# A change to a kernel

A Trainium2 kernel in Tile for eight cores. Each change is traced through the code before it is run; then its result is given, and at the end why.

## The inputs

From the reference program:

~~~python
D_MODEL = 1024
BATCH = 1
SEQ = 256
DEPTH = 1
DEC_BATCH = 1
DEC_SEQ = 1024
PAST_LEN = 128
N_ATT_HEADS = 16
N_KV_GROUPS = 4
ATT_HEAD_DIM = D_MODEL // N_ATT_HEADS
ATT_WIDTH = N_ATT_HEADS * ATT_HEAD_DIM
KV_WIDTH = N_KV_GROUPS * ATT_HEAD_DIM
WINDOW = 128
BLOCK = 128
N_MLSTM_HEADS = 4
MLSTM_WIDTH = D_MODEL
MLSTM_HEAD_DIM = MLSTM_WIDTH // N_MLSTM_HEADS
CHUNK = 128
FORGET_BIAS = 3.0
D_FF = 2816
CONV_WIDTH = 3
EPS = 1e-6
SPLIT_SIZES = (ATT_WIDTH, KV_WIDTH, KV_WIDTH,
               MLSTM_WIDTH, MLSTM_WIDTH, MLSTM_WIDTH, MLSTM_WIDTH,
               2 * N_MLSTM_HEADS, 2 * N_MLSTM_HEADS, 2 * D_MODEL)
IN_WIDTH = int(sum(SPLIT_SIZES))
SPLIT_POINTS = tuple(int(c) for c in np.cumsum(SPLIT_SIZES)[:-1])
kernel_name = "hybrid_bidir_mlstm_swa_encoder"
F32 = jnp.float32
_drawn_inputs = setup_float32
def setup_float32(seed: int = 0) -> dict:
    key = jax.random.key(0)
    ks = jax.random.split(key, 20)
    nrm = lambda k, shape, s: jax.random.normal(k, shape, F32) * s
    gain = lambda k, n: 1.0 + nrm(k, (DEPTH, n), 0.05)
    return {
        "x_prompt": nrm(ks[0], (BATCH, SEQ, D_MODEL), 1.0),
        "x_sample": nrm(ks[1], (DEC_BATCH, DEC_SEQ, D_MODEL), 1.0),
        "pre_mix_norm": gain(ks[2], D_MODEL),
        "w_in": nrm(ks[3], (DEPTH, D_MODEL, IN_WIDTH), D_MODEL ** -0.5),
        "b_in": nrm(ks[4], (DEPTH, IN_WIDTH), 0.02),
        "attn_sink": nrm(ks[5], (DEPTH, N_ATT_HEADS), 0.5),
        "mlstm_norm": gain(ks[6], MLSTM_WIDTH),
        "w_att_branch": nrm(ks[7], (DEPTH, ATT_WIDTH, D_MODEL), ATT_WIDTH ** -0.5),
        "w_mlstm_branch": nrm(ks[8], (DEPTH, MLSTM_WIDTH, D_MODEL), MLSTM_WIDTH ** -0.5),
        "w_out": nrm(ks[9], (DEPTH, D_MODEL, D_MODEL), D_MODEL ** -0.5),
        "post_mix_norm": gain(ks[10], D_MODEL),
        "pre_ffn_norm": gain(ks[11], D_MODEL),
        "w_ffn_up": nrm(ks[12], (DEPTH, D_MODEL, 2 * D_FF), D_MODEL ** -0.5),
        "ffn_conv_w": nrm(ks[13], (DEPTH, CONV_WIDTH, D_FF), CONV_WIDTH ** -0.5),
        "ffn_conv_b": nrm(ks[14], (DEPTH, D_FF), 0.02),
        "w_ffn_down": nrm(ks[15], (DEPTH, D_FF, D_MODEL), D_FF ** -0.5),
        "post_ffn_norm": gain(ks[16], D_MODEL),
    }
def setup_float32(seed=0):
    import zlib
    import numpy as np
    out = dict(_drawn_inputs(seed))
    spreads = {}
    factors = {'attn_sink': 7.523, 'ffn_conv_b': 4.97}
    for name, (base, spread) in spreads.items():
        noise = np.random.default_rng([zlib.crc32(name.encode()), seed]).standard_normal(out[name].shape)
        drawn = base * np.exp(spread * noise) if base else spread * noise
        out[name] = __import__('jax').numpy.asarray(drawn.astype(out[name].dtype))
    for name, factor in factors.items():
        out[name] = (out[name] * factor).astype(out[name].dtype)
    return out
def setup_inputs():
    return {k: jnp.asarray(v).astype(jnp.bfloat16) for k, v in setup_float32(0).items()}
~~~

## The kernel

This version passes the check below. Parts that the changes do not touch are left out, as marked.

~~~python
import numpy as np
import ml_dtypes
import concourse.bass as bass
from concourse import mybir
from concourse.replica_groups import get_hbm_peer
BF = mybir.dt.bfloat16
F32 = mybir.dt.float32
ACTF = mybir.ActivationFunctionType
ALU = mybir.AluOpType
AX = mybir.AxisListType
EPS = 1e-6
BIG = 1e30
D, FF = 1024, 2816
O_AQ, O_AK, O_AV, O_MQ, O_MK, O_MV, O_MO, O_IF, O_G = 0, 1024, 1280, 1536, 2560, 3584, 4608, 5632, 5648
def input_shard_spec():
    return {}
def _consts():
    p = np.arange(128)
    eye = np.eye(128)
    ij = np.concatenate([eye, eye[:, ::-1]], axis=1).astype(ml_dtypes.bfloat16)
    dist = np.full((128, 4, 128), BIG)
    q, k = p[:, None], p[None, :]
# ... lines 23 to 44 left out
def kernel(tc, ins, outs):
    from contextlib import ExitStack
    nc = tc.nc
    G8 = [list(range(8))]
    pid = nc.partition_id()
    a = pid % 2
    b = pid // 2
    W = {k: ins[k] for k in ins}
    xp, xs = W["x_prompt"][0], W["x_sample"][0]
    w_in, b_in = W["w_in"][0], W["b_in"][0]
    ij_np, cb_np, oh_np, tab_np = _consts()
    ij_d = nc.inline_tensor(ij_np, name="ij_c")
    cb_d = nc.inline_tensor(cb_np, name="cb_c")
    oh_d = nc.inline_tensor(oh_np, name="oh_c")
    tab_d = nc.inline_tensor(tab_np, name="tab_c")
    gdram = [nc.dram_tensor(f"gath{h}", [8, 82, 1024], BF) for h in range(2)]
    with ExitStack() as es:
        pool = es.enter_context(tc.sbuf_pool(name="pool", bufs=1))
        wk = es.enter_context(tc.sbuf_pool(name="wk", bufs=2))
        ring1 = es.enter_context(tc.sbuf_pool(name="ring1", bufs=5))
        esP, esA, esM = ExitStack(), ExitStack(), ExitStack()
        ps = esP.enter_context(tc.psum_pool(name="ps", bufs=1))
        pa = esA.enter_context(tc.sbuf_pool(name="pa", bufs=1, reuse_waits="tile"))
        def T(shape, dt=BF, name=None):
            return pool.tile(shape, dt, name=name)
        def TA(shape, dt=BF, name=None):
            return pa.tile(shape, dt, name=name)
        def pmm():
            return ps.tile([128, 512], F32, name="mm", tag="mm", bufs=2)
        def psc():
            return ps.tile([128, 512], F32, name="sc", tag="sc", bufs=2)
        def ptr():
            return ps.tile([128, 1024], BF, name="tr", tag="tr", bufs=2)
        def pacc():
            return ps.tile([128, 512], F32, name="acc", tag="acc", bufs=2)
        def mm(out, pairs):
            n = len(pairs)
            for i, (l, r) in enumerate(pairs):
                nc.tensor.matmul(out, lhsT=l, rhs=r, start=(i == 0), stop=(i == n - 1))
        def wch(ring=None):
            return (ring or ring1).tile([128, 8, 1024], BF, name="wch", tag="wch")
        r_att = T([128, 384], BF, "r_att")
        r_k = T([128, 1280], BF, "r_k")
        r_v = T([128, 5 * 257], BF, "r_v")
        r_g = T([128, 16], F32, "r_g")
        yrA = T([128, 8, 168], BF, "yrA")
        yrM = T([128, 8, 168], BF, "yrM")
        def wslice(off, mul, n):
            return w_in[:, bass.ds(off + b * mul, n)].rearrange("(k p) c -> p k c", p=128)
        def kp(ap):
            return ap.rearrange("(k p) c -> p k c", p=128)
        wX, wA, wB = wch(), wch(), wch()
        xt = [wX[:, i, :] for i in range(5)]
        wbc = T([128, 1024], BF, "wbc")
        perm = T([128, 128], BF, "perm")
        nc.sync.dma_start(out=xt[0], in_=xp[bass.ds(a * 128, 128), :])
        nc.sync.dma_start(out=wbc[:], in_=W["pre_mix_norm"][0:1, :].to_broadcast([128, 1024]))
        nc.sync.dma_start(out=perm[:], in_=ij_d[:, bass.ds(a * 128, 128)])
        nc.scalar.dma_start(out=wA[:, :, 0:256], in_=wslice(O_MV, 256, 256))
        nc.scalar.dma_start(out=wA[:, :, 256:320], in_=wslice(O_AV, 64, 64))
        nc.scalar.dma_start(out=wA[:, :, 320:336], in_=kp(w_in[:, O_IF:O_IF + 16]))
        for i in range(4):
            nc.sync.dma_start(out=xt[1 + i], in_=xs[bass.ds((a * (7 - 2 * i) + i) * 128, 128), :])
        brow = T([1, 592], BF, "brow")
        for off, mul, n, c0 in ((O_MV, 256, 256, 0), (O_AV, 64, 64, 256), (O_MO, 256, 256, 336)):
            nc.sync.dma_start(out=brow[0:1, c0:c0 + n], in_=b_in[bass.ds(off + b * mul, n)].unsqueeze(0))
        nc.sync.dma_start(out=brow[0:1, 320:336], in_=b_in[O_IF:O_IF + 16].unsqueeze(0))
        nc.sync.dma_start(out=wA[:, :, 336:400], in_=wslice(O_AK, 64, 64))
        nc.sync.dma_start(out=wA[:, :, 464:720], in_=wslice(O_AQ, 256, 256))
        prow = T([9, 128], BF, "prow")
        for off, r0 in ((O_AQ, 0), (O_MQ, 2), (O_MK, 4)):
            nc.sync.dma_start(out=prow[r0:r0 + 2, :], in_=b_in[bass.ds(off + b * 256, 256)].rearrange("(j p) -> j p", p=128))
        nc.sync.dma_start(out=prow[6:7, 0:64], in_=b_in[bass.ds(O_AK + b * 64, 64)].unsqueeze(0))
        nc.sync.dma_start(out=prow[6:7, 64:128], in_=b_in[bass.ds(O_AK + b * 64, 64)].unsqueeze(0))
        nc.sync.dma_start(out=prow[7:9, :], in_=W["mlstm_norm"][0, bass.ds(b * 256, 256)].rearrange("(j p) -> j p", p=128))
        nc.sync.dma_start(out=wB[:, :, 0:256], in_=wslice(O_MK, 256, 256))
        cb = TA([128, 1024], BF, "cb")
        nc.gpsimd.dma_start(out=cb[:], in_=cb_d[:])
        ij = T([128, 256], BF, "ij")
        nc.gpsimd.dma_start(out=ij[:], in_=ij_d[:])
        tab = T([128, 8], F32, "tab")
        nc.sync.dma_start(out=tab[:], in_=tab_d[bass.ds(pid, 1), :].to_broadcast([128, 8]))
        sink16 = T([128, 4], BF, "sink16")
        nc.sync.dma_start(out=sink16[:], in_=W["attn_sink"][0:1, bass.ds(b * 4, 4)].to_broadcast([128, 4]))
        nc.sync.dma_start(out=wB[:, :, 256:512], in_=wslice(O_MQ, 256, 256))
        nc.sync.dma_start(out=wA[:, :, 720:976], in_=wslice(O_MO, 256, 256))
        ohb = TA([5, 640], BF, "ohb")
        nc.sync.dma_start(out=ohb[:], in_=oh_d[:])
        xo = [wX[:, 5 + h, :] for h in range(2)]
        S = pid
        S7 = 7 - S
        nc.sync.dma_start(out=xo[0][0:1, :], in_=xp[bass.ds((S * 16 + 255) % 256, 1), :])
        nc.sync.dma_start(out=xo[0][1:18, :], in_=xp[bass.ds(S * 16, 17), :])
        nc.sync.dma_start(out=xo[0][18:19, :], in_=xs[bass.ds((S * 64 + 1023) % 1024, 1), :])
        nc.sync.dma_start(out=xo[0][19:84, :], in_=xs[bass.ds(S * 64, 65), :])
        nc.sync.dma_start(out=xo[1][0:65, :], in_=xs[bass.ds(S7 * 64 + 511, 65), :])
        nc.sync.dma_start(out=xo[1][65:66, :], in_=xs[bass.ds((S7 * 64 + 576) % 1024, 1), :])
        nc.sync.dma_start(out=xo[1][66:83, :], in_=xp[bass.ds(S7 * 16 + 127, 17), :])
        nc.sync.dma_start(out=xo[1][83:84, :], in_=xp[bass.ds((S7 * 16 + 144) % 256, 1), :])
        pst = wX[:, 7, 0:128]
        r0 = 0
        for ap, n in ((b_in[O_G:O_G + 2048], 16), (W["post_mix_norm"][0], 8), (W["pre_ffn_norm"][0], 8), (W["post_ffn_norm"][0], 8),
                      (W["ffn_conv_w"][0].rearrange("t c -> (t c)"), 66), (W["ffn_conv_b"][0], 22)):
            nc.sync.dma_start(out=pst[r0:r0 + n, :], in_=ap.rearrange("(j p) -> j p", p=128))
            r0 += n
        onesb = T([128, 128], BF, "onesb")
        nc.vector.memset(onesb[:], 1.0)
        half_c = T([128, 1], F32, "half_c")
        nc.vector.memset(half_c[:], -0.5)
        epsc = T([128, 1], F32, "epsc")
        nc.vector.memset(epsc[:], EPS)
        ones_f = TA([128, 128], F32, "ones_f")
        nc.vector.memset(ones_f[:], 1.0)
        ysA = TA([128, 8, 168], BF, "ysA")
        ysM = TA([128, 8, 168], BF, "ysM")
        nc.vector.memset(ysA[:], 0.0)
        nc.vector.memset(ysM[:], 0.0)
        I_b = ij[:, 0:128]
        J_b = ij[:, 128:256]
        dist = cb[:, 0:512]
        mskU, mskD = cb[:, 768:896], cb[:, 896:1024]
        mL, m7 = tab[:, 4:5], tab[:, 5:6]
        hT = TA([128, 8, 640], BF, "hT")
        ss = T([128, 8], F32, "ss")
        v = TA([128, 5, 257], BF, "v")
        av = TA([128, 5, 64], BF, "av")
        gall = T([128, 5, 16], F32, "gall")
        nc.vector.memset(v[:, :, 256:257], 1.0)
        def rms_rows(x, np_, col, out):
            junk = wk.tile([128, 1024], BF, name="junk", tag="junk", bufs=1)
            nc.scalar.activation(junk[0:np_, :], x, ACTF.Square, accum_out=ss[0:np_, col:col + 1])
            st = wk.tile([128, 2], F32, name="st", tag="st")
            nc.gpsimd.tensor_scalar(st[0:np_, 0:1], ss[0:np_, col:col + 1], 1.0 / D, EPS, op0=ALU.mult, op1=ALU.add)
            nc.gpsimd.tensor_tensor(st[0:np_, 1:2], st[0:np_, 0:1], half_c[0:np_, :], op=ALU.pow)
            nc.vector.scalar_tensor_tensor(out, x, st[0:np_, 1:2], wbc[0:np_, :], op0=ALU.mult, op1=ALU.mult)
        def t_norm(i):
            h = wk.tile([128, 1024], BF, name="h", tag="h")
            rms_rows(xt[i], 128, i, h[:])
            pt = ptr()
            for k in range(8):
                nc.tensor.transpose(pt[:, k * 128:(k + 1) * 128], h[:, k * 128:(k + 1) * 128], perm[:])
            p3 = pt[:].rearrange("p (k t) -> p k t", k=8)
            nc.scalar.copy(hT[:, 0:4, i * 128:(i + 1) * 128], p3[:, 0:4, :])
            nc.vector.tensor_copy(hT[:, 4:8, i * 128:(i + 1) * 128], p3[:, 4:8, :])
        def t_tok(i):
            pg = pmm()
            mm(pg[:, 0:336], [(hT[:, k, i * 128:(i + 1) * 128], wA[:, k, 0:336]) for k in range(8)] + [(onesb[0:1, :], brow[0:1, 0:336])])
            nc.vector.tensor_copy(v[:, i, 0:256], pg[:, 0:256])
            nc.scalar.copy(av[:, i, :], pg[:, 256:320])
            nc.scalar.copy(gall[:, i, :], pg[:, 320:336])
# ... lines 195 to 206 left out
        mnorm = bcol[:, 7:9]
        nc.gpsimd.tensor_copy(wA[:, :, 400:464], wA[:, :, 336:400])
        nsink = T([128, 4], F32, "nsink")
        nc.gpsimd.tensor_scalar(nsink[:], sink16[:], -1.0, None, op0=ALU.mult)
        Dh = TA([128, 4, 512], F32, "Dh")
        for r in range(4):
            nc.gpsimd.tensor_scalar(Dh[:, r, :], dist, tab[:, r:r + 1], None, op0=ALU.mult)
        cf = TA([128, 512], F32, "cf")
        nc.gpsimd.tensor_copy(cf[:, 0:256], cb[:, 512:768])
        nc.gpsimd.tensor_copy(cf[:, 256:512], ij[:])
        triU, triD, I_f, J_f = cf[:, 0:128], cf[:, 128:256], cf[:, 256:384], cf[:, 384:512]
        def proj1(dst, w, c, scale, bc, c0):
            pg = pmm()
            mm(pg[:, 0:320], [(w[:, k, c:c + 128], hT[:, k, c0:c0 + 320]) for k in range(8)])
            nc.scalar.activation(dst[:, c0:c0 + 320], pg[:, 0:320], ACTF.Identity, bias=bcol[:, bc:bc + 1], scale=scale)
        kT = TA([128, 2, 640], BF, "kT")
        akT = TA([128, 640], BF, "akT")
        aqT = TA([128, 2, 640], BF, "aqT")
        mqT = TA([128, 2, 640], BF, "mqT")
        og = TA([128, 5, 256], BF, "og")
        for c0 in (0, 320):
            proj1(akT[:], wA, 336, 1.0, 6, c0)
        s_att = TA([128, 384], BF, "s_att")
        nc.gpsimd.tensor_copy(s_att[:, 0:128], akT[:, 0:128])
        nc.gpsimd.tensor_copy(s_att[:, 128:256], akT[:, 512:640])
        nc.gpsimd.tensor_copy(s_att[:, 256:320], av[:, 0, :])
        nc.gpsimd.tensor_copy(s_att[:, 320:384], av[:, 4, :])
        oR = [None, None]
        cc = es.enter_context(tc.collective(
            replica_groups=G8,
            shared_outs=[r_att[:], r_k[:], r_v[:], r_g[:], yrA[:], yrM[:], gdram[0][:], gdram[1][:]],
            sems=7))
        def pair_send(sem, sends):
            for arm in tc.SwitchCoreId([mybir.EngineType.Pool], n=128):
                pr = get_hbm_peer(arm.pa)
                to = dict(pid=pr.peer_pid, routing_id=pr.peer_routing_id, dma_engine_mask=pr.peer_dma_mask)
                for dst, src in sends:
                    cc.remote_dma(dst, src, remote_sem=cc.sems[sem], **to)
            cc.wait_inc(cc.sems[sem], 16 * len(sends), acquire=[d for d, _ in sends])
        for j in range(2):
            for c0 in (0, 320):
                proj1(aqT[:, j, :], wA, 464 + 128 * j, -0.125, j, c0)
        def chunk(src3, ring=None):
            t = wch(ring)
            nc.sync.dma_start(out=t[:], in_=src3)
            return t
# ... lines 253 to 259 left out
        def f_mo(i):
            pg = pmm()
            mm(pg[:, 0:256], [(hT[:, k, i * 128:(i + 1) * 128], wA[:, k, 720:976]) for k in range(8)] + [(onesb[0:1, :], brow[0:1, 336:592])])
            th = wk.tile([128, 256], F32, name="oth", tag="oth")
            nc.scalar.activation(th[:], pg[:, 0:256], ACTF.Tanh, scale=0.5)
            nc.gpsimd.tensor_scalar(og[:, i, :], th[:], 0.5, 0.5, op0=ALU.mult, op1=ALU.add)
        def f_own(h):
            idm = I_b[0:84, 0:84] if h == 0 else J_b[0:84, 44:128]
            hh = wk.tile([128, 1024], BF, name="hh", tag="h")
            rms_rows(xo[h][0:84, :], 84, 5 + h, hh[0:84, :])
            for src, dst in ((xo[h], xTo), (hh, hTo)):
                pt = ptr()
                for k in range(8):
                    nc.tensor.transpose(pt[:, k * 84:(k + 1) * 84], src[0:84, k * 128:(k + 1) * 128], idm)
                nc.vector.tensor_copy(dst[:, :, h * 84:(h + 1) * 84], pt[:, 0:672].rearrange("p (k t) -> p k t", k=8))
            for c in (h * 84, h * 84 + 18):
                nc.gpsimd.tensor_scalar(xTo[:, :, c:c + 1], xTo[:, :, c:c + 1], mL, None, op0=ALU.mult)
        def f_pst():
            pt = ptr()
            nc.tensor.transpose(pt[:, 0:128], pst, I_b)
            nc.vector.tensor_copy(pcol[:], pt[:, 0:128])
            nc.gpsimd.tensor_scalar(bgh[:], pcol[:, 0:16], 0.5, None, op0=ALU.mult)
        def f_gate(m):
            pg = pmm()
            w = wg[m // 8]
            mm(pg[:, 0:168], [(w[:, k, (m % 8) * 128:(m % 8 + 1) * 128], hTo[:, k, :]) for k in range(8)])
            th = wk.tile([128, 168], BF, name="gth", tag="gth")
            nc.scalar.activation(th[:], pg[:, 0:168], ACTF.Tanh, scale=0.5, bias=bgh[:, m:m + 1])
            nc.gpsimd.tensor_scalar(gt[:, m, :], th[:], 0.5, 0.5, op0=ALU.mult, op1=ALU.add)
        def ymov(yr, kt, h0, h1):
            bb, j = kt // 2, kt % 2
            return yr[:, 2 * bb + h0:2 * bb + h1, j * 84:(j + 1) * 84]
        def f_wa(m):
            pg = pmm()
            mm(pg[:, 0:168].rearrange("p (a c) -> p a c", a=2), [(wa[:, k, m * 128:(m + 1) * 128], ymov(yrA, k, 0, 2)) for k in range(8)])
            nc.vector.tensor_tensor(mA[:, m, :], pg[:, 0:168], gt[:, m, :], op=ALU.mult)
        gsel = T([128, 4, 5], F32, "gsel")
# ... lines 297 to 309 left out
        def g0():
            for c, e in enumerate((a * 4 + b, (1 - a) * 4 + b, a * 4 + b + 8, (1 - a) * 4 + b + 8)):
                nc.vector.tensor_copy(gsel[:, c, :].unsqueeze(2), gall[:, :, bass.ds(e, 1)])
            nc.vector.tensor_scalar(fx[:, 0, :], gsel[:, 2:4, :].rearrange("p c i -> p (c i)"), 3.0, None, op0=ALU.add)
            nc.scalar.activation(fx[:, 1, :], fx[:, 0, :], ACTF.Abs)
            nc.scalar.activation(fx[:, 2, :], fx[:, 1, :], ACTF.Exp, scale=-1.0)
            nc.scalar.activation(fx[:, 3, :], fx[:, 2, :], ACTF.Ln, bias=1.0)
            nc.vector.scalar_tensor_tensor(lf[:], fx[:, 0, :], 0.0, fx[:, 3, :], op0=ALU.min, op1=ALU.subtract)
        def g1():
            pg = pacc()
            nc.tensor.matmul(pg[:, 0:5], lhsT=triU, rhs=lf[:, 0:5], start=True, stop=True)
            nc.tensor.matmul(pg[:, 5:10], lhsT=triD, rhs=lf[:, 5:10], start=True, stop=True)
            nc.tensor.matmul(pg[:, 16:26], lhsT=ones_f[:], rhs=lf[:], start=True, stop=True)
            nc.vector.tensor_copy(tot[:], pg[:, 16:26])
            nc.vector.memset(pre[:], 0.0)
            for i in (2, 3, 4):
                nc.gpsimd.tensor_tensor(pre[:, i:i + 1], pre[:, i - 1:i], tot[:, i - 1:i], op=ALU.add)
            for i in (3, 2, 1):
                nc.vector.tensor_tensor(pre[:, 5 + i:6 + i], pre[:, 6 + i:7 + i], tot[:, 6 + i:7 + i], op=ALU.add)
            nc.vector.tensor_tensor(Bc[:], pg[:, 0:10], pre[:], op=ALU.add)
            nc.vector.tensor_tensor(u[:], gsel[:, 0:2, :].rearrange("p c i -> p (c i)"), Bc[:], op=ALU.subtract)
        def g2():
            pu = pacc()
            nc.tensor.transpose(pu[0:5, 0:128], u[:, 0:5], I_f)
            nc.tensor.transpose(pu[0:5, 128:256], u[:, 5:10], J_f)
            nc.vector.tensor_copy(ur[0:5, :], pu[0:5, 0:256])
            for d in range(2):
                nc.vector.tensor_tensor_scan(scn[0:5, d * 128:(d + 1) * 128], ur[0:5, d * 128:(d + 1) * 128], ur[0:5, d * 128:(d + 1) * 128],
                                             -BIG, op0=ALU.max, op1=ALU.max)
                nc.vector.tensor_scalar(dg[0:5, d * 5:d * 5 + 5], I_f[0:5, 0:5], scn[0:5, d * 128 + 127:d * 128 + 128], None, op0=ALU.mult)
            nc.vector.tensor_copy(scd[0:5, ::-1], scn[0:5, 128:256])
        def g3():
            pb = pacc()
            nc.tensor.matmul(pb[:, 0:10], lhsT=ones_f[0:5, :], rhs=dg[0:5, :], start=True, stop=True)
            nc.tensor.matmul(pb[:, 10:15], lhsT=scn[0:5, 0:128], rhs=I_b[0:5, 0:5], start=True, stop=True)
            nc.tensor.matmul(pb[:, 15:20], lhsT=scd[0:5, :], rhs=I_b[0:5, 0:5], start=True, stop=True)
            nc.vector.tensor_copy(bm[:], pb[:, 0:20])
            nc.vector.memset(cu[:], 0.0)
# ... lines 348 to 355 left out
        def f_kx():
            pair_send(1, [(r_k[:], kT[:].rearrange("p j t -> p (j t)")), (r_v[:], v[:].rearrange("p i e -> p (i e)"))])
        def f_gx():
            pair_send(2, [(r_g[:], sg[:])])
# ... lines 360 to 362 left out
        F = fillers.append
        def fk(j, c0):
            return lambda: proj1(kT[:, j, :], wB, 128 * j, 0.0625, 4 + j, c0)
        def fq(j, c0):
            return lambda: proj1(mqT[:, j, :], wB, 256 + 128 * j, 1.0, 2 + j, c0)
# ... lines 368 to 376 left out
        def fill(n):
            for _ in range(n):
                if fillers:
                    fillers.pop(0)()
        pm = esM.enter_context(tc.sbuf_pool(name="pm", bufs=2, reuse_waits="tile"))
        def pm1(shape, dt=BF, name=None):
            return pm.tile(shape, dt, name=name, bufs=1)
        def kb(i0, i1):
            return akT[:, i0 * 128:i1 * 128]
        def avs(i0, i1):
            return [av[:, i, :] for i in range(i0, i1)]
        def segs_of(i):
            if i == 0:
                return [(kb(0, 1), avs(0, 1), 1, 2), (r_att[:, 0:128], [r_att[:, 256:320]], 3, 4)]
            if i == 1:
                return [(kb(1, 3), avs(1, 3), 1, 3)]
            if i < 4:
                return [(kb(i - 1, i + 2), avs(i - 1, i + 2), 0, 3)]
            return [(kb(3, 5), avs(3, 5), 0, 2), (r_att[:, 128:256], [r_att[:, 320:384]], 3, 4)]
        def to_send(ys, yo, i, scale):
            pt = ptr()
            for j in range(2):
# ... lines 399 to 422 left out
        def at_s(p):
            i, rp = order[p // 2], p % 2
            if rp == 0:
                blk[i] = dict(nm=pm.tile([128, 4], F32, name="anm", tag="anm", bufs=3), sm=pm.tile([128, 16], F32, name="asm", tag="asm", bufs=3))
            B = blk[i]
            B[rp] = pm.tile([128, 2, 384], BF, name="P", tag="P", bufs=3)
            for rr in range(2):
# ... lines 430 to 432 left out
                sS = pm.tile([128, 384], F32, name="sS", tag="sS", bufs=3)
# ... lines 434 to 451 left out
        def at_t(p):
            i, rp = order[p // 2], p % 2
            B = blk[i]
            nb = sum(len(x[1]) for x in segs_of(i))
            pT = ptr()
            for rr in range(2):
                for j in range(nb):
                    nc.tensor.transpose(pT[:, (rr * nb + j) * 128:(rr * nb + j + 1) * 128], B[rp][:, rr, j * 128:(j + 1) * 128], I_b)
            PT = pm.tile([128, 768], BF, name="PT", tag="PT", bufs=3)
            nc.vector.tensor_copy(PT[:, 0:2 * nb * 128], pT[:, 0:2 * nb * 128])
            B[rp] = PT
        def at_v(p):
            i, rp = order[p // 2], p % 2
            B = blk[i]
# ... lines 466 to 472 left out
            if rp == 1:
# ... lines 474 to 476 left out
                yo = pm.tile([128, 256], BF, name="yo", tag="yo")
# ... lines 478 to 495 left out
        incA = cc.remote_dma_broadcast_einops(yrA[:], ysA[:], remote_sem=cc.sems[3], rearrange="R p S f -> S p R f")
        cc.wait_inc(cc.sems[3], incA, acquire=[yrA[:]])
        while fillers and len(fillers) > 16:
            fill(1)
# ... lines 500 to 538 left out
        def scores(ksrc, n0, n1):
            pS = psc()
            mm(pS[:, 0:n1 - n0], [(ksrc(j), mqT[:, j, n0:n1]) for j in range(2)])
            return pS
# ... lines 543 to 545 left out
        rk = r_k[:].rearrange("p (j t) -> p j t", j=2)
        rv = r_v[:].rearrange("p (i e) -> p i e", i=5)
        def expw():
            return pm.tile([128, 512], BF, name="ew", tag="ew", bufs=3)
        def own_tile(jb):
            n0, n1 = (0, 128) if jb == 0 else (128, 640)
            pS = scores(lambda j: kT[:, j, jb * 128:(jb + 1) * 128], n0, n1)
            c = 0 if jb == 0 else (jb - 1) * 128
            e = expw()
            nc.scalar.activation(e[:, c:c + 128], Gd[:, 0, jb, :], ACTF.Exp, scale=-1.0, bias=ucol[:, jb:jb + 1])
            hi = n1 - n0
            if c + 128 < hi:
                nc.scalar.activation(e[:, c + 128:hi], Gb[:, 0, n0 + c + 128:n1], ACTF.Exp, scale=-1.0, bias=ucol[:, jb:jb + 1])
            nc.vector.tensor_tensor(Aup[:, jb, c:hi], pS[:, c:hi], e[:, c:hi], op=ALU.mult)
            e = expw()
            nc.scalar.activation(e[:, c:c + 128], Gd[:, 1, jb, :], ACTF.Exp, scale=-1.0, bias=ucol[:, 5 + jb:6 + jb])
            if c > 0:
                nc.scalar.activation(e[:, 0:c], Gb[:, 1, n0:n0 + c], ACTF.Exp, scale=-1.0, bias=ucol[:, 5 + jb:6 + jb])
            nc.vector.tensor_tensor(Adn[:, jb, 0:c + 128], pS[:, 0:c + 128], e[:, 0:c + 128], op=ALU.mult)
        def peer_tile(jb):
            n0, n1 = (0, 128) if jb == 0 else (128, 640)
            pS = scores(lambda j: rk[:, j, jb * 128:(jb + 1) * 128], n0, n1)
            e = expw()
            nc.scalar.activation(e[:, 0:n1 - n0], Gb[:, 1, n0:n1], ACTF.Exp, scale=-1.0, bias=r_g[:, jb:jb + 1])
            nc.vector.tensor_tensor(Apt[:, jb, 0:n1 - n0], pS[:, 0:n1 - n0], e[:, 0:n1 - n0], op=ALU.mult)
        def fin_a(i):
            c = 0 if i == 0 else (i - 1) * 128
            if i == 0:
                up = [(Aup[:, 0, 0:128], v[:, 0, :])]
                dn = [(Adn[:, 0, 0:128], v[:, 0, :]), (Apt[:, 0, 0:128], rv[:, 0, :])]
            else:
                up = [(Aup[:, j, c:c + 128], v[:, j, :]) for j in range(1, i + 1)]
                dn = [(Adn[:, j, c:c + 128], v[:, j, :]) for j in range(i, 5)] + [(Apt[:, j, c:c + 128], rv[:, j, :]) for j in range(1, 5)]
# ... lines 579 to 582 left out
            st = pm.tile([128, 8], F32, name="mst", tag="mst", bufs=4)
            for d, p_ in ((0, pU), (1, pD)):
                nc.vector.tensor_scalar(st[:, 6 + d:7 + d], p_[:, 256:257], -1.0, flo[:, d * 5 + i:d * 5 + i + 1], op0=ALU.mult, op1=ALU.max)
                nc.vector.tensor_tensor(st[:, d:d + 1], p_[:, 256:257], st[:, 6 + d:7 + d], op=ALU.max)
            nc.vector.reciprocal(st[:, 2:4], st[:, 0:2])
            t1 = pm.tile([128, 256], F32, name="mt1", tag="mt1")
            nc.scalar.activation(t1[:], pU[:, 0:256], ACTF.Copy, scale=st[:, 2:3])
            nc.vector.scalar_tensor_tensor(t1[:], pD[:, 0:256], st[:, 3:4], t1[:], op0=ALU.mult, op1=ALU.add)
            nc.vector.tensor_tensor(t1[:], t1[:], og[:, i, :], op=ALU.mult)
            jk = pm.tile([128, 256], BF, name="mjk", tag="mjk")
            nc.scalar.activation(jk[:], t1[:], ACTF.Square, accum_out=st[:, 4:5])
            nc.gpsimd.tensor_scalar(st[:, 5:6], st[:, 4:5], 1.0 / 256, EPS, op0=ALU.mult, op1=ALU.add)
            nc.gpsimd.tensor_tensor(st[:, 6:7], st[:, 5:6], half_c[:], op=ALU.pow)
            yo = pm.tile([128, 256], BF, name="yom", tag="yo")
            nc.vector.tensor_scalar(yo[:], t1[:], st[:, 6:7], None, op0=ALU.mult)
            return yo
        for jb in range(5):
# ... lines 600 to 605 left out
        def fix(yr):
            y5 = yr[:].rearrange("p (b a) (j c) -> p b a j c", a=2, j=2)
            for a0 in range(2):
                for d, s in ((17, 16), (83, 82)):
                    dst = y5[:, :, a0, :, d:d + 1].squeeze(3)
                    src = y5[:, :, 1 - a0, :, s:s + 1].squeeze(3)
                    nc.vector.scalar_tensor_tensor(dst, src, m7, dst, op0=ALU.mult, op1=ALU.add)
        for m in range(8):
            F(lambda m=m: f_wa(m))
        prev = None
        fix(yrA)
        for i in (0, 1, 2, 3, 4):
            yo = fin_a(i)
            if prev is not None:
                to_send(ysM, prev[0], prev[1], mnorm)
            fill(1)
            prev = (yo, i)
        to_send(ysM, prev[0], prev[1], mnorm)
        incM = cc.remote_dma_broadcast_einops(yrM[:], ysM[:], remote_sem=cc.sems[4], rearrange="R p S f -> S p R f")
        cc.wait_inc(cc.sems[4], incM, acquire=[yrM[:]])
        while fillers:
            fill(1)
        esM.close()
        esA.close()
        esP.close()
        ps = es.enter_context(tc.psum_pool(name="psb", bufs=1))
        pbp = es.enter_context(tc.sbuf_pool(name="pbp", bufs=1, reuse_waits="tile"))
        wkb = es.enter_context(tc.sbuf_pool(name="wkb", bufs=2, reuse_waits="tile"))
        ring2 = es.enter_context(tc.sbuf_pool(name="ring2", bufs=3, reuse_waits="tile"))
        def TB(shape, dt=BF, name=None):
            return pbp.tile(shape, dt, name=name)
        def pb_():
            return ps.tile([128, 512], F32, name="b", tag="b", bufs=6)
        def pacc2():
            return ps.tile([128, 512], F32, name="ac2", tag="ac2", bufs=2)
        bgc, wpm, wpf, wpo = pcol[:, 0:16], pcol[:, 16:24], pcol[:, 24:32], pcol[:, 32:40]
        cw = [pcol[:, 40 + 22 * t:62 + 22 * t] for t in range(3)]
        cbv = pcol[:, 106:128]
        up_w = W["w_ffn_up"][0]
        wu = [None] * 6
        def up_chunk(c, ring):
            n = 512 if c < 5 else 256
            t = wch(ring)
            nc.sync.dma_start(out=t[:, :, 0:n], in_=kp(up_w[:, c * 512:c * 512 + n]))
            nc.sync.dma_start(out=t[:, :, 512:512 + n], in_=kp(up_w[:, FF + c * 512:FF + c * 512 + n]))
            wu[c] = t
        wd = [None] * 3
        def dn_chunk(c, ring):
            n = 8 if c < 2 else 6
            t = wch(ring)
            nc.sync.dma_start(out=t[:, 0:n, :], in_=kp(W["w_ffn_down"][0, c * 1024:c * 1024 + n * 128, :]))
            wd[c] = t
        up_chunk(0, ring1)
        up_chunk(1, ring1)
        up_chunk(2, ring2)
        up_chunk(3, ring2)
        up_chunk(4, ring2)
        up_chunk(5, ring1)
        fix(yrM)
        mg = TB([128, 8, 168], BF, "mg")
        x1 = TB([128, 8, 168], F32, "x1")
        h2 = TB([128, 8, 168], BF, "h2")
        def bc(col, n, w):
            return col.unsqueeze(2).to_broadcast([128, n, w])
        def merge(h):
            c0 = h * 84
            for q in range(2):
                pg = pb_()
                p3 = pg[:, 0:336].rearrange("p (m t) -> p m t", m=4)
                for m4 in range(4):
                    m = q * 4 + m4
                    mm(p3[:, m4, :], [(wm[:, k, m * 128:(m + 1) * 128], ymov(yrM, k, h, h + 1).squeeze(1)) for k in range(8)])
                t = wkb.tile([128, 4, 84], F32, name="mgt", tag="mgt")
                nc.vector.tensor_tensor(t[:], p3, gt[:, 8 + q * 4:12 + q * 4, c0:c0 + 84], op=ALU.mult)
                nc.vector.tensor_tensor(mg[:, q * 4:q * 4 + 4, c0:c0 + 84], t[:], mA[:, q * 4:q * 4 + 4, c0:c0 + 84], op=ALU.add)
        def warm(func):
            d = wkb.tile([1, 1], F32, name="warm", tag="warm")
            nc.scalar.activation(d[:], epsc[0:1, :], func)
        def rstd_bc(sq, n):
            pn = pacc2()
            mm(pn[:, 0:n], [(onesb[:], sq[:, m, 0:n]) for m in range(8)])
            s_ = wkb.tile([128, 84], F32, name="rs", tag="rs")
            nc.scalar.activation(s_[:, 0:n], pn[:, 0:n], ACTF.Sqrt, scale=1.0 / D, bias=epsc[:])
            r_ = wkb.tile([128, 84], F32, name="rr", tag="rr")
            nc.vector.reciprocal(r_[:, 0:n], s_[:, 0:n])
            return r_
        def normed(po, n, wcol):
            sq = wkb.tile([128, 8, 84], BF, name="sq", tag="sq")
            ow = wkb.tile([128, 8, 84], F32, name="ow", tag="ow")
            per = 8 // len(po)
            for q in range(len(po)):
                sl = slice(q * per, q * per + per)
                p3 = po[q][:, 0:per * n].rearrange("p (m t) -> p m t", m=per)
                nc.scalar.activation(sq[:, sl, 0:n], p3, ACTF.Square)
                nc.vector.tensor_tensor(ow[:, sl, 0:n], p3, bc(wcol[:, sl], per, n), op=ALU.mult)
            return ow, rstd_bc(sq, n)
        def wo_mm(h):
            po = []
            for q in range(2):
                pg = pb_()
                po.append(pg)
                for m4 in range(4):
                    m = q * 4 + m4
                    mm(pg[:, m4 * 84:(m4 + 1) * 84], [(wo[:, k, m * 128:(m + 1) * 128], mg[:, k, h * 84:h * 84 + 84]) for k in range(8)])
            return po
        def mix_norm(h, po):
            c0 = h * 84
            ow, rs = normed(po, 84, wpm)
            sq2 = wkb.tile([128, 8, 84], BF, name="sq2", tag="sq")
            for q in range(2):
                sl = slice(q * 4, q * 4 + 4)
                nc.vector.tensor_tensor(ow[:, sl, :], ow[:, sl, :], rs[:, 0:84].unsqueeze(1).to_broadcast([128, 4, 84]), op=ALU.mult)
                nc.vector.tensor_tensor(x1[:, sl, c0:c0 + 84], ow[:, sl, :], xTo[:, sl, c0:c0 + 84], op=ALU.add)
                nc.scalar.activation(sq2[:, sl, :], x1[:, sl, c0:c0 + 84], ACTF.Square)
            xw = wkb.tile([128, 8, 84], F32, name="xw", tag="xw", bufs=1)
            nc.vector.tensor_tensor(xw[:], x1[:, :, c0:c0 + 84], bc(wpf, 8, 84), op=ALU.mult)
            rs2 = rstd_bc(sq2, 84)
            nc.vector.tensor_tensor(h2[:, :, c0:c0 + 84], xw[:], rs2[:, 0:84].unsqueeze(1).to_broadcast([128, 8, 84]), op=ALU.mult)
        warm(ACTF.Sqrt)
        merge(0)
        po0 = wo_mm(0)
        merge(1)
        mix_norm(0, po0)
        po1 = wo_mm(1)
        dn_chunk(0, ring1)
        dn_chunk(1, ring1)
        mix_norm(1, po1)
        f = TB([128, 22, 2, 82], BF, "f")
        def up_mm(i, pg, h0, h1):
            w = wu[i // 4]
            ca = (i % 4) * 128
            for z in range(2):
                mm(pg[:, z * 168 + h0 * 84:z * 168 + h1 * 84], [(w[:, k, z * 512 + ca:z * 512 + ca + 128], h2[:, k, h0 * 84:h1 * 84]) for k in range(8)])
        def up_act(i, pg):
            asb = wkb.tile([128, 168], F32, name="asb", tag="asb")
            nc.scalar.copy(asb[:], pg[:, 0:168])
            def shifted(off0, off1):
                base = asb[:]
                return bass.AP(tensor=base.tensor, offset=base.offset + off0, ap=[base.ap[0], [84 + off1 - off0, 2], [1, 82]])
            cv = wkb.tile([128, 2, 82], F32, name="cv", tag="cv")
            nc.vector.tensor_scalar(cv[:], shifted(1, 1), cw[1][:, i:i + 1], None, op0=ALU.mult)
            nc.vector.scalar_tensor_tensor(cv[:], shifted(0, 2), cw[0][:, i:i + 1], cv[:], op0=ALU.mult, op1=ALU.add)
            nc.vector.scalar_tensor_tensor(cv[:], shifted(2, 0), cw[2][:, i:i + 1], cv[:], op0=ALU.mult, op1=ALU.add)
            ge = wkb.tile([128, 2, 82], F32, name="ge", tag="ge")
            nc.scalar.activation(ge[:], cv[:], ACTF.Gelu_apprx_tanh, bias=cbv[:, i:i + 1])
            nc.vector.tensor_tensor(f[:, i, :, :], ge[:], pg[:, 168:336].rearrange("p (a c) -> p a c", a=2)[:, :, 1:83], op=ALU.mult)
        pgs = [pb_() for _ in range(4)]
        for h in range(2):
            for i in range(4):
                up_mm(i, pgs[i], h, h + 1)
        for i in range(4):
            up_act(i, pgs[i])
        for i in range(4, 22):
            pg = pb_()
            up_mm(i, pg, 0, 2)
            up_act(i, pg)
            if i == 12:
                dn_chunk(2, ring2)
        warm(ACTF.Sqrt)
        for h in range(2):
            nb = 4 if h == 0 else 2
            per = 8 // nb
            po = [pb_() for _ in range(nb)]
            def dmm(m, k0, k1):
                for k in range(k0, k1):
                    nc.tensor.matmul(po[m // per][:, (m % per) * 82:(m % per + 1) * 82], lhsT=wd[k // 8][:, k % 8, m * 128:(m + 1) * 128],
                                     rhs=f[:, k, h, :], start=(k == 0), stop=(k == 21))
            if h == 0:
# ... lines 774 to 776 left out
                for m in (1, 3, 5, 7):
                    dmm(m, 0, 22)
            else:
                for m in range(8):
                    dmm(m, 0, 22)
            ow, rs = normed(po, 82, wpo)
            ob = wkb.tile([128, 8, 84], BF, name="ob", tag="sq")
            pt = ps.tile([128, 1024], BF, name="trb", tag="b", bufs=6)
            for q in range(2):
                sl = slice(q * 4, q * 4 + 4)
                nc.vector.tensor_tensor(ow[:, sl, 0:82], ow[:, sl, 0:82], rs[:, 0:82].unsqueeze(1).to_broadcast([128, 4, 82]), op=ALU.mult)
                dst = ob[:, sl, 0:82] if h == 0 else ob[:, sl, 81::-1]
                nc.vector.tensor_tensor(dst, ow[:, sl, 0:82], x1[:, sl, h * 84 + 1:h * 84 + 83], op=ALU.add)
                for m in range(q * 4, q * 4 + 4):
                    nc.tensor.transpose(pt[0:82, m * 128:(m + 1) * 128], ob[:, m, 0:82], I_b)
            oA = wk.tile([128, 1024], BF, name="oA", tag="h")
            nc.vector.tensor_copy(oA[0:82, 0:512], pt[0:82, 0:512])
            nc.scalar.copy(oA[0:82, 512:1024], pt[0:82, 512:1024])
            inc = cc.remote_dma_broadcast_einops(gdram[h][:], oA[0:82, :], remote_sem=cc.sems[5 + h], repeat="R p f -> S R p f")
            cc.wait_inc(cc.sems[5 + h], inc, acquire=[gdram[h][:]])
            if h == 0:
                nc.sync.dma_start(out=outs[0][0, 0:128, :].rearrange("(s p) d -> s p d", p=16), in_=gdram[0][:, 0:16, :])
                nc.scalar.dma_start(out=outs[1][0, 0:512, :].rearrange("(s p) d -> s p d", p=64), in_=gdram[0][:, 18:82, :])
            else:
                for s in range(8):
                    nc.sync.dma_start(out=outs[1][0, 960 - 64 * s:1024 - 64 * s, :], in_=gdram[1][s, 0:64, :])
                    nc.scalar.dma_start(out=outs[0][0, 240 - 16 * s:256 - 16 * s, :], in_=gdram[1][s, 66:82, :])
~~~

## The check

Each version is built for the chip and then run in the instruction-level simulator with its race detector on. The run must end, and the outputs must be finite and agree with the reference within bounds. A version can fail by a data race, a semaphore race, a deadlock, NaN or inf, wrong values, a read of memory that it has not written, or a refusal by the build. The simulator fills memory that was never written with NaN and refuses most reads of bytes that still belong to an earlier tile. Tile gives a tile its slot at its first write; tiles of one tag take their slots in the order in which the code first writes them, while other ready work may be reordered; a deadlock over slots is found when the kernel is built.

## Change 1, to the kernel above

~~~diff
--- before.py
+++ after.py
@@ -2,7 +2,7 @@
 import ml_dtypes
 import concourse.bass as bass
 from concourse import mybir
-from concourse.replica_groups import get_hbm_peer
+from concourse.replica_groups import get_cc_xor_peer_info, get_hbm_peer
 BF = mybir.dt.bfloat16
 F32 = mybir.dt.float32
 ACTF = mybir.ActivationFunctionType
@@ -57,7 +57,6 @@
     cb_d = nc.inline_tensor(cb_np, name="cb_c")
     oh_d = nc.inline_tensor(oh_np, name="oh_c")
     tab_d = nc.inline_tensor(tab_np, name="tab_c")
-    gdram = [nc.dram_tensor(f"gath{h}", [8, 82, 1024], BF) for h in range(2)]
     with ExitStack() as es:
         pool = es.enter_context(tc.sbuf_pool(name="pool", bufs=1))
         wk = es.enter_context(tc.sbuf_pool(name="wk", bufs=2))
@@ -98,12 +97,13 @@
         wbc = T([128, 1024], BF, "wbc")
         perm = T([128, 128], BF, "perm")
         nc.sync.dma_start(out=xt[0], in_=xp[bass.ds(a * 128, 128), :])
+        nc.scalar.dma_start(out=xt[1], in_=xs[bass.ds(a * 7 * 128, 128), :])
         nc.sync.dma_start(out=wbc[:], in_=W["pre_mix_norm"][0:1, :].to_broadcast([128, 1024]))
         nc.sync.dma_start(out=perm[:], in_=ij_d[:, bass.ds(a * 128, 128)])
         nc.scalar.dma_start(out=wA[:, :, 0:256], in_=wslice(O_MV, 256, 256))
         nc.scalar.dma_start(out=wA[:, :, 256:320], in_=wslice(O_AV, 64, 64))
         nc.scalar.dma_start(out=wA[:, :, 320:336], in_=kp(w_in[:, O_IF:O_IF + 16]))
-        for i in range(4):
+        for i in range(1, 4):
             nc.sync.dma_start(out=xt[1 + i], in_=xs[bass.ds((a * (7 - 2 * i) + i) * 128, 128), :])
         brow = T([1, 592], BF, "brow")
         for off, mul, n, c0 in ((O_MV, 256, 256, 0), (O_AV, 64, 64, 256), (O_MO, 256, 256, 336)):
@@ -147,12 +147,14 @@
                       (W["ffn_conv_w"][0].rearrange("t c -> (t c)"), 66), (W["ffn_conv_b"][0], 22)):
             nc.sync.dma_start(out=pst[r0:r0 + n, :], in_=ap.rearrange("(j p) -> j p", p=128))
             r0 += n
+        epsc = T([128, 1], F32, "epsc")
+        nc.vector.memset(epsc[:], EPS)
+        warm0 = T([128, 1], F32, "warm0")
+        nc.scalar.activation(warm0[:], epsc[:], ACTF.Sqrt)
         onesb = T([128, 128], BF, "onesb")
         nc.vector.memset(onesb[:], 1.0)
         half_c = T([128, 1], F32, "half_c")
         nc.vector.memset(half_c[:], -0.5)
-        epsc = T([128, 1], F32, "epsc")
-        nc.vector.memset(epsc[:], EPS)
         ones_f = TA([128, 128], F32, "ones_f")
         nc.vector.memset(ones_f[:], 1.0)
         ysA = TA([128, 8, 168], BF, "ysA")
@@ -170,12 +172,16 @@
         av = TA([128, 5, 64], BF, "av")
         gall = T([128, 5, 16], F32, "gall")
         nc.vector.memset(v[:, :, 256:257], 1.0)
-        def rms_rows(x, np_, col, out):
+        def rms_rows(x, np_, col, out, act_sqrt=True):
             junk = wk.tile([128, 1024], BF, name="junk", tag="junk", bufs=1)
             nc.scalar.activation(junk[0:np_, :], x, ACTF.Square, accum_out=ss[0:np_, col:col + 1])
             st = wk.tile([128, 2], F32, name="st", tag="st")
-            nc.gpsimd.tensor_scalar(st[0:np_, 0:1], ss[0:np_, col:col + 1], 1.0 / D, EPS, op0=ALU.mult, op1=ALU.add)
-            nc.gpsimd.tensor_tensor(st[0:np_, 1:2], st[0:np_, 0:1], half_c[0:np_, :], op=ALU.pow)
+            if act_sqrt:
+                nc.scalar.activation(st[0:np_, 0:1], ss[0:np_, col:col + 1], ACTF.Sqrt, scale=1.0 / D, bias=epsc[0:np_, :])
+                nc.vector.reciprocal(st[0:np_, 1:2], st[0:np_, 0:1])
+            else:
+                nc.gpsimd.tensor_scalar(st[0:np_, 0:1], ss[0:np_, col:col + 1], 1.0 / D, EPS, op0=ALU.mult, op1=ALU.add)
+                nc.gpsimd.tensor_tensor(st[0:np_, 1:2], st[0:np_, 0:1], half_c[0:np_, :], op=ALU.pow)
             nc.vector.scalar_tensor_tensor(out, x, st[0:np_, 1:2], wbc[0:np_, :], op0=ALU.mult, op1=ALU.mult)
         def t_norm(i):
             h = wk.tile([128, 1024], BF, name="h", tag="h")
@@ -232,10 +238,11 @@
         nc.gpsimd.tensor_copy(s_att[:, 256:320], av[:, 0, :])
         nc.gpsimd.tensor_copy(s_att[:, 320:384], av[:, 4, :])
         oR = [None, None]
-        cc = es.enter_context(tc.collective(
+        esC = ExitStack()
+        cc = esC.enter_context(tc.collective(
             replica_groups=G8,
-            shared_outs=[r_att[:], r_k[:], r_v[:], r_g[:], yrA[:], yrM[:], gdram[0][:], gdram[1][:]],
-            sems=7))
+            shared_outs=[r_att[:], r_k[:], r_v[:], r_g[:], yrA[:], yrM[:]],
+            sems=6))
         def pair_send(sem, sends):
             for arm in tc.SwitchCoreId([mybir.EngineType.Pool], n=128):
                 pr = get_hbm_peer(arm.pa)
@@ -266,7 +273,7 @@
         def f_own(h):
             idm = I_b[0:84, 0:84] if h == 0 else J_b[0:84, 44:128]
             hh = wk.tile([128, 1024], BF, name="hh", tag="h")
-            rms_rows(xo[h][0:84, :], 84, 5 + h, hh[0:84, :])
+            rms_rows(xo[h][0:84, :], 84, 5 + h, hh[0:84, :], act_sqrt=False)
             for src, dst in ((xo[h], xTo), (hh, hTo)):
                 pt = ptr()
                 for k in range(8):
@@ -625,6 +632,7 @@
         cc.wait_inc(cc.sems[4], incM, acquire=[yrM[:]])
         while fillers:
             fill(1)
+        esC.close()
         esM.close()
         esA.close()
         esP.close()
@@ -646,6 +654,9 @@
         def up_chunk(c, ring):
             n = 512 if c < 5 else 256
             t = wch(ring)
+            if c >= 2:
+                nc.gpsimd.tensor_copy(t[0:1, 0, 0:1], yrM[0:1, 0, 0:1])
+                nc.gpsimd.tensor_copy(t[0:1, 0, 512:513], yrM[0:1, 0, 0:1])
             nc.sync.dma_start(out=t[:, :, 0:n], in_=kp(up_w[:, c * 512:c * 512 + n]))
             nc.sync.dma_start(out=t[:, :, 512:512 + n], in_=kp(up_w[:, FF + c * 512:FF + c * 512 + n]))
             wu[c] = t
@@ -761,6 +772,9 @@
             up_act(i, pg)
             if i == 12:
                 dn_chunk(2, ring2)
+            if i == 20:
+                g = [wch(ring2), wch(ring2)]
+                c2 = es.enter_context(tc.collective(replica_groups=G8, shared_outs=[g[0][:], g[1][:]], sems=2))
         warm(ACTF.Sqrt)
         for h in range(2):
             nb = 4 if h == 0 else 2
@@ -792,12 +806,23 @@
             oA = wk.tile([128, 1024], BF, name="oA", tag="h")
             nc.vector.tensor_copy(oA[0:82, 0:512], pt[0:82, 0:512])
             nc.scalar.copy(oA[0:82, 512:1024], pt[0:82, 512:1024])
-            inc = cc.remote_dma_broadcast_einops(gdram[h][:], oA[0:82, :], remote_sem=cc.sems[5 + h], repeat="R p f -> S R p f")
-            cc.wait_inc(cc.sems[5 + h], inc, acquire=[gdram[h][:]])
+            for arm in tc.SwitchCoreId([mybir.EngineType.Pool], n=128):
+                r = arm.logical % 8
+                pr = get_cc_xor_peer_info(arm.logical, r)
+                c2.remote_dma(g[h][0:82, r, :], oA[0:82, :], remote_sem=c2.sems[h], pid=pr.peer_pid, routing_id=pr.peer_routing_id,
+                              dma_engine_mask=pr.peer_dma_mask)
+                if r == 0:
+                    c2.wait_inc(c2.sems[h], sum(bin(get_cc_xor_peer_info(arm.logical + q, q).peer_dma_mask).count("1") for q in range(8)),
+                                acquire=[g[h][:]])
             if h == 0:
-                nc.sync.dma_start(out=outs[0][0, 0:128, :].rearrange("(s p) d -> s p d", p=16), in_=gdram[0][:, 0:16, :])
-                nc.scalar.dma_start(out=outs[1][0, 0:512, :].rearrange("(s p) d -> s p d", p=64), in_=gdram[0][:, 18:82, :])
+                po_, so_ = outs[0][0, 0:128, :], outs[1][0, 0:512, :]
+                pr_, sr_ = slice(0, 16), slice(18, 82)
             else:
-                for s in range(8):
-                    nc.sync.dma_start(out=outs[1][0, 960 - 64 * s:1024 - 64 * s, :], in_=gdram[1][s, 0:64, :])
-                    nc.scalar.dma_start(out=outs[0][0, 240 - 16 * s:256 - 16 * s, :], in_=gdram[1][s, 66:82, :])
+                po_, so_ = outs[0][0, 128:256, :], outs[1][0, 512:1024, :]
+                pr_, sr_ = slice(66, 82), slice(0, 64)
+            def ov(ap, p):
+                v_ = ap.rearrange("(s p) d -> p s d", p=p)
+                return v_ if h == 0 else v_[:, ::-1, :]
+            nc.sync.dma_start(out=ov(so_, 64)[0:32], in_=g[h][sr_.start:sr_.start + 32])
+            nc.scalar.dma_start(out=ov(so_, 64)[32:64], in_=g[h][sr_.start + 32:sr_.stop])
+            nc.sync.dma_start(out=ov(po_, 16), in_=g[h][pr_])
~~~

### Trace

1. The diff in order.
 - The import gains `get_cc_xor_peer_info`. `gdram` goes.
 - `xt[1]` moves to the scalar queue, and the loop starts at 1.
 - `epsc` moves up. `warm0` is a new [128, 1] F32 tile written by a ScalarE Sqrt.
 - `rms_rows` gains a Sqrt and reciprocal path. `f_own` keeps the pow path.
 - `cc` moves to `esC` with six shared outputs and `sems=6`. `esC.close()` comes after the last filler.
 - `up_chunk` for c >= 2 gains two one-element GpSimd copies from `yrM`.
 - At i == 20, two `wch(ring2)` tiles become `g`, shared outputs of a second collective `c2` with two semaphores.
 - The two broadcasts become one `c2.remote_dma` per arm, with `wait_inc` under `if r == 0`. The output DMAs then read `g`.

2. The moved load. The old loop at i=0 gave `(a * 7 + 0) * 128`, and the new line gives `a * 7 * 128`. Trips 1, 2 and 3 still fill `xt[2]` to `xt[4]`. For a=1 the blocks are 7, 6, 5, 4, as before. Every row of `xt` keeps exactly one writer.

3. `epsc` is set by memset just before `warm0` reads it, and `warm0` has no reader. The new norm computes sqrt(ss/1024 + EPS), then its reciprocal, which equals the old power of -0.5. The `bias=epsc[0:np_, :]` operand is a [128, 1] pointer scalar in SBUF, and `np_` is 128 on this path. `st[:, 0:1]` is written by ScalarE before VectorE reads it, and `st[:, 1:2]` before the multiply. Square followed by Sqrt needs a table load at most, which the Trainium skill's ScalarE page says the back end places before each activation that needs one. The values hold.

4. Does `sems=6` cover the first collective? The printed uses are `cc.sems[1]`, `[2]`, `[3]` and `[4]`, and indices 5 and 6 belonged only to the removed broadcasts. The call that fills `r_att` is not printed, so its index is not visible. `esC.close()` follows `cc.wait_inc(cc.sems[4], incM, acquire=[yrM[:]])` and the filler loop, so no printed use of `cc` comes after the close.

5. The `up_chunk` copies. For c=2 the first write to `t` is now `t[0:1, 0, 0:1]`, then `t[0:1, 0, 512:513]`. The DMAs over columns 0:512 and 512:1024 overwrite both. For c=5, n=256, the second DMA covers 512:768, so element 512 is overwritten too. `yrM` has been acquired. Source and destination are SBUF and both BF, legal for GpSimd. Tile orders the two writers, and the weights end up intact.

6. Slots of `ring2`, three buffers. Chunks 2, 3, 4 take slots 0, 1, 2. `dn_chunk(2, ring2)` at i=12 follows chunk 2's last use at i=11, so it takes slot 0. `g[0]` takes slot 1 from chunk 3 (i=12 to 15), and `g[1]` takes slot 2 from chunk 4 (i=16 to 19). At i=20 `wu[5]`, from `ring1`, is in use. So both slots can become free, and `wd[2]` is not displaced. No cycle over slots appears, and 16 KiB per tile adds no space.

7. Output geometry. For h=0, rows 0:16 go to prompt 0:128 and rows 18:82 to sample 0:512, by sender. For h=1 the old destination for s=0 was 960, and `512 + 64 * (7 - 0)` is also 960. For s=7 both give 512. The prompt gives 240 for s=0 and 128 for s=7 both ways. The split 18:50 and 50:82 covers 64 rows, and `g[h][0:82, r, :]` supplies them. The reversed dimension is not dim 0 of the SBUF side, so the partition rule holds.

8. Who writes `g`? The arm runs `r = arm.logical % 8`, then `pr = get_cc_xor_peer_info(arm.logical, r)`. By its name the helper gives the peer at `logical ^ r`.
 - Logical 0: r=0, peer 0.
 - Logical 3: r=3, peer 0.
 - Logical 7: r=7, peer 0.
 - Logical 11: r=3, peer 8, the first core of its own group of eight.

 The wait confirms this reading. It sums masks for senders `arm.logical + q` with xor q, all of which land on the arm with r=0. Each core issues one `remote_dma` per h, all to rank 0. Rank 0 receives eight slices, waits for the summed engine counts, and acquires `g[h]`.

9. Does the sum on rank 0 match its increments? Each term is the bit count of the mask with which that sender sends. If each engine posts one increment, the wait needs all eight senders. The old pair wait used 16 for a send with a peer mask, which this expression gives when sixteen bits are set. `sems[0]` and `sems[1]` serve h=0 and h=1 apart, so increments do not mix.

10. What do ranks 1 to 7 read? The output DMAs stand outside the arm loop, so every core runs `in_=g[h][...]`. On rank 3 no sender targets its `g`, no local instruction writes it, and no wait is executed there. Its `g[0]` is slot 1, whose bytes were last written by the load of up chunk 3, and its `g[1]` is slot 2, from chunk 4. Is there another writer under the name `g`? The only lines naming it are `wch(ring2)`, `shared_outs`, `remote_dma`, `acquire` and the reads. Declaring a shared output moves no data. The removed broadcast with `repeat="R p f -> S R p f"` had filled every core's copy.

11. Consequence. On seven cores the read is of bytes that belong to an earlier tile, or of a tile never written. The stated simulator refuses the former. If it let the read through, those cores would store up-projection weights as outputs. Only a check that looks at rank 0 alone, with a tile claim made by the collective, would let this pass, and the printed lines show neither.

12. Weighing. Steps 2 to 7 close, and rank 0's gather in steps 8 and 9 is consistent. The fault in step 10 is met on every schedule by ranks 1 to 7 at the first output DMA for h=0. The expected failure is a read of another tile's or unwritten bytes. The remaining doubt is whether the non-root cores count, since the `if r == 0` design is consistent for the root.

Verdict before the run: it reads memory that it has not written, or goes out of bounds (chance of passing: 42 in 100).

### Result

The version read memory that it had not written, or went out of bounds.

~~~text
concourse.bass_interp.WorkerFailure: Worker process crashed during simulation: 2 (exit code 1), 4 (exit code 1)
Worker 2 raised RuntimeError: Attempt to read data for sbuf tensor wch_3203 (id: 310) accessed memory that's potentially conflicting with
- wch_2202 (line 84, id: 216)
(The other workers' errors are in this exception's `raised`, and on stderr.)
~~~

## Trying a fix

Steps 10 and 11 found this fault. Worker 2 read `wch_3203` (id 310), likely a `g` tile, over bytes of `wch_2202` (id 216), likely the up chunk formerly in that `ring2` slot. All seven non-root ranks lack a writer for `g`; workers 2 and 4 reported it.

~~~diff
--- before.py
+++ after.py
@@ -807,12 +807,6 @@
             nc.vector.tensor_copy(oA[0:82, 0:512], pt[0:82, 0:512])
             nc.scalar.copy(oA[0:82, 512:1024], pt[0:82, 512:1024])
-            for arm in tc.SwitchCoreId([mybir.EngineType.Pool], n=128):
-                r = arm.logical % 8
-                pr = get_cc_xor_peer_info(arm.logical, r)
-                c2.remote_dma(g[h][0:82, r, :], oA[0:82, :], remote_sem=c2.sems[h], pid=pr.peer_pid, routing_id=pr.peer_routing_id,
-                              dma_engine_mask=pr.peer_dma_mask)
-                if r == 0:
-                    c2.wait_inc(c2.sems[h], sum(bin(get_cc_xor_peer_info(arm.logical + q, q).peer_dma_mask).count("1") for q in range(8)),
-                                acquire=[g[h][:]])
+            inc = c2.remote_dma_broadcast_einops(g[h][0:82, :, :], oA[0:82, :], remote_sem=c2.sems[h], repeat="R p f -> S p R f")
+            c2.wait_inc(c2.sems[h], inc, acquire=[g[h][:]])
             if h == 0:
                 po_, so_ = outs[0][0, 0:128, :], outs[1][0, 0:512, :]
~~~

Each core now receives all eight 82-row slices in `g[h]`, and its output DMAs wait for that count, so no rank reads an old tile. SBUF tiles, slots, `c2` and both semaphores stay, and no space is added. The main risk is the pattern `R p f -> S p R f` into an SBUF slice of 82 partitions. A second is the handover of the `ring2` slots to remote writers, which the first fault may have hidden. Chance of passing: 70 in 100.

The patched version passed the check.

The run confirms that `R p f -> S p R f` builds into an 82-partition SBUF slice and that the reads are no longer refused; the patched version was not run on a chip. The patch cures the fault, since every core's `g[h]` now has senders and an awaited count. It gives up the gather to one core and the explicit xor sends; the SBUF tiles, `c2` and the new output DMAs stay. The run does not show whether the check compares the other cores' outputs.

## Why change 1 failed

The rule is the checker's: the simulator refuses most reads of bytes that still belong to an earlier tile, these output DMAs' reads of `g` among them, and a declared count on another core's arm moves no data. Before the change, the broadcast with `repeat="R p f -> S R p f"` filled `gdram[h]` on every core. On a chip (not run) the failing version would make the non-root cores store stale bytes, with no trap shown; rank 0's data does not depend on that read.

The trace in hindsight. The forecast was right, and by the real cause. Step 10 decided it, and step 8 rightly put all eight slices on rank 0. One clause of step 10 is false, that no wait is executed on rank 3: `wait_inc` only declares a count, and a read after the arms join waits for the largest count announced in any arm, which the join pads up to on the other cores. That wait brings no data, so the finding stands. Step 9 rests on a guess, that each engine posts one increment; the patched version replaces that sum with the broadcast's own `inc`. Step 6's slots are a derivation; the message names two `wch` tiles without their chunks, and the patched version keeps the same requests and passed. Step 12's doubt is settled as far as reads go: a refused read on a non-root core fails the check. Whether those cores' outputs are compared stays open. Step 4's unprinted index for `r_att` did not fail in the patched version, which keeps `sems=6`.

To carry over. When a broadcast to all cores becomes a gather to one, check on every other core who writes the receive tile before any read that stands outside the switch arms.
